# A change to a kernel

A Trainium2 kernel in raw Bass. Each change is traced through the code before it is run; then its result is given, and at the end why.

## The inputs

From the reference program:

~~~python
D_MODEL = 1024
BATCH = 1
SEQ = 512
DEPTH = 1
ATTN_HEADS = 8
ATTN_HEAD_DIM = 64
ATTN_WIDTH = ATTN_HEADS * ATTN_HEAD_DIM
IDX_HEADS = 8
IDX_DIM = 64
TOPK_MAX = 256
Q_BLOCK = 128
REL_BUCKETS = 32
REL_MAX_DISTANCE = 128
RWKV_HEADS = 8
RWKV_HEAD_DIM = 64
RWKV_WIDTH = RWKV_HEADS * RWKV_HEAD_DIM
DECAY_LORA = 64
AAA_LORA = 64
GATE_LORA = 160
FFN_HIDDEN = ((8 * D_MODEL + 3 * 256 - 1) // (3 * 256)) * 256
RMS_EPS = 1e-6
GN_EPS = 64e-5
ATTN_SPLITS = (ATTN_WIDTH, ATTN_WIDTH, ATTN_WIDTH, IDX_HEADS * IDX_DIM, IDX_DIM, IDX_HEADS)
RWKV_SPLITS = (RWKV_WIDTH, RWKV_WIDTH, RWKV_WIDTH, DECAY_LORA, AAA_LORA, GATE_LORA)
ATTN_IN = sum(ATTN_SPLITS)
RWKV_IN = sum(RWKV_SPLITS)
GATE_IN = 2 * D_MODEL
IN_WIDTH = ATTN_IN + RWKV_IN + GATE_IN
_first_inputs = first_inputs
_narrow_inputs = first_inputs
CHUNK = 64
D_RNN = 1280
RNN_HEADS = 20
RNN_HEAD_DIM = D_RNN // RNN_HEADS
CONV_WIDTH = 4
LRU_C = 8.0
D_SGU = 1024
SGU_GROUPS = 8
SGU_BLOCK = 128
N_BRANCH = 2
def setup_inputs(seed=0):
    out = dict(first_inputs(seed))
    for name, value in second_inputs(seed + 1).items():
        if name != "x":
            out[name + "_2"] = value
    for name, value in third_inputs(seed + 2).items():
        if name != "x":
            out[name + "_3"] = value
    return out
def setup_inputs(seed=0):
    import zlib
    import numpy as np
    out = dict(_drawn_inputs(seed))
    spreads = {}
    factors = {'norm_mix_g_2': 2.677,
     'lru_lambda_2': 82.104,
     'a_log_3': 2.977,
     'g_norm_mlp_3': 2.869,
     'conv_w_2': 26.448,
     'conv_b_2': 55.36,
     'lru_w_a_2': 29.344,
     'lru_b_a_2': 64.0,
     'lru_w_x_2': 25.672,
     'lru_b_x_2': 64.0,
     'w_branch_a_2': 8.0}
    for name, (base, spread) in spreads.items():
        noise = np.random.default_rng([zlib.crc32(name.encode()), seed]).standard_normal(out[name].shape)
        drawn = base * np.exp(spread * noise) if base else spread * noise
        out[name] = __import__('jax').numpy.asarray(drawn.astype(out[name].dtype))
    for name, factor in factors.items():
        out[name] = (out[name] * factor).astype(out[name].dtype)
    return out
~~~

## The kernel

This version passes the check below. Parts that the changes do not touch are left out, as marked.

~~~python
from contextlib import ExitStack
import numpy as np
import concourse.bass as bass
from concourse import mybir
F32 = mybir.dt.float32
F32R = mybir.dt.float32r
ALU = mybir.AluOpType
ACT = mybir.ActivationFunctionType
P = 128
T = 512
NT = T // P
D = 1024
DC = D // P
HD = 64
RING = 4
SLAB = DC
LOOK = 2
# ... lines 18 to 30 left out
MERGE_SLABS = {"w_merge1": [8], "w_merge2": [6, 6, 6], "w_merge3": [6, 6]}
GATES = {1: 2, 2: 2, 3: 3}
EARLY_2, EARLY_M, EARLY_L = 7, 5, 8
STAGING = 3
NREL = T + P
BUCKETS = 32
VEC = {}
# ... lines 38 to 78 left out
    for base in (0, 32):
# ... lines 80 to 92 left out
    def up(self, sem):
        self.made[sem.name] = self.made.get(sem.name, 0) + 1
        return 1
    def own(self, sem):
        return self.made[sem.name]
    def next(self, sem, k=1):
        self.seen[sem.name] = self.seen.get(sem.name, 0) + k
        return self.seen[sem.name]
def program(nc, a, out):
    ctx = ExitStack()
    with ctx:
        def twice(name, shape):
            at = nc.sbuf_base
            plain = ctx.enter_context(nc.sbuf_tensor(name, shape, F32))
            return plain, nc.alloc_sbuf_tensor_at(f"{name}_r", shape, F32R, offset=at)
        xh_at = -(-nc.sbuf_base // 32) * 32
        xh = ctx.enter_context(nc.sbuf_tensor("xh", [P, DC, T], F32R))
        xh_plain = nc.alloc_sbuf_tensor_at("xh_plain", [P, DC, T], F32, offset=xh_at)
        x_raw, xl = twice("x_raw", [P, DC, T])
        slab, slab_low = twice("slab", [P, RING, SLAB * P])
        slab_high = ctx.enter_context(nc.sbuf_tensor("slab_high", [P, RING, SLAB * P], F32R))
        staging = ctx.enter_context(nc.sbuf_tensor("staging", [P, STAGING, T], F32))
        cst = ctx.enter_context(nc.sbuf_tensor("cst", [P, NCST], F32))
        vec = ctx.enter_context(nc.sbuf_tensor("vec", [P, NVEC], F32))
# ... lines 117 to 123 left out
        def S(name):
            if name not in sems:
                sems[name] = ctx.enter_context(nc.semaphore(name))
            return sems[name]
        psum_for = {"act": S("psum_for_act"), "dve": S("psum_for_dve"),
                    "act_beside": S("beside_for_act"), "dve_beside": S("beside_for_dve")}
        evac_by = {"act": S("evac_by_act"), "dve": S("evac_by_dve"),
                   "act_beside": S("beside_by_act"), "dve_beside": S("beside_by_dve")}
        landed = [S(f"slab_landed_{i}") for i in range(RING)]
        def W(i, n=1):
            if i >= NW:
                g, k = divmod(i - NW, DC)
                return (x_raw if g else xh_plain)[:, k:k + n, :].rearrange("p c t -> p (c t)")
            return work[:, i * T:(i + n) * T]
        def W3(i, n):
            return W(i, n).rearrange("p (c t) -> p c t", c=n)
        def WR(i, n=1):
            g, k = divmod(i, GROUP)
            assert k + n <= GROUP
            return work_r[g][:, k * T:(k + n) * T]
        def plain(ap):
            return ap.bitcast(F32)
# ... lines 146 to 162 left out
        def feed_forward(up, n_up, down, parts):
            ups = [(up, n_up * sum(parts[:p]), n_up * k, DC) for p, k in enumerate(parts)]
            downs = [(f"{down}_{p}", 0, DC, k) for p, k in enumerate(parts)]
            return [ups[0]] + [x for p in range(1, len(parts)) for x in (ups[p], downs[p - 1])] + [downs[-1]]
        AHEAD_M, AHEAD_L, IN_GDN, FIRST_D = 16, 16, (16, 16), 12
        stream = [("w_in_a", 0, 32, DC), ("w_gates1", 0, 16, DC), ("w_merge1", 0, 8, 0), ("w_out1", 0, DC, DC)]
# ... lines 169 to 180 left out
        merge_slabs = MERGE_SLABS
        def ffn_stages(name, parts):
            order = [("up", 0)] + [x for p in range(1, len(parts)) for x in (("up", p), ("down", p - 1))]
            order += [("down", len(parts) - 1)]
            return [(f"{kind}{name}_{p}", p, kind == "up") for kind, p in order]
        def hidden_at(p):
# ... lines 187 to 192 stand in the diff
                if t < n + nb * DC:
                    j, g = divmod(t - n, nb)
                    return a[f"gates_{block_no}"][j, :, g * T:(g + 1) * T]
                n += nb * DC
# ... lines 197 to 207 left out
        AFTER_ATTENTION = 16
# ... lines 209 to 222 left out
        def _(pe):
            n = Count()
            handed = {"act": 0, "dve": 0, "act_beside": 0, "dve_beside": 0}
            last = [None] * 8
            slabs = [0]
            begun = S("slab_begun")
            def hand(b, who):
                handed[who] += 1
                last[b] = (evac_by[who], handed[who])
                return 1
            def mark(stage):
                handed_at[stage] = dict(handed)
            def product(b, weights, moving, start, stop):
                wh, wl = weights
                mh, ml = moving
                first = pe.matmul(bank[b][:, :], wh, mh, start=start, stop=False)
                pe.matmul(bank[b][:, :], wh, ml, start=False, stop=False)
                end = pe.matmul(bank[b][:, :], wl, mh, start=False, stop=stop)
                return first, end
            def dense(stage, n_slabs, kc, moving, whos, ready):
# ... lines 243 to 247 left out
                def some(i, count, first):
                    for j in range(count):
                        slot = (base + j) % RING
                        pe.wait_ge(S("slab_split"), i * RING + (base + j + 1))
# ... lines 252 to 254 left out
                        else:
                            pe.wait_ge(evac_by[who_of[j]], hand0[who_of[j]] + rank[j] + 1 +
                                       each[who_of[j]] * (i - 1))
                        for k in range(kc):
# ... lines 259 to 261 left out
                            one, ins = product(j, (slab_high[:, slot, at], slab_low[:, slot, at]), moving(k),
                                               k == 0, k == kc - 1)
                            if k == 0:
                                one.then_inc(begun, 1)
# ... lines 266 to 278 left out
            early = [0]
            early_blocks = [None]
            def early_gates(products):
                for _ in range(products):
                    t, k = divmod(early[0], DC)
                    b = t % 4
                    if k == 0:
                        slot = slabs[0] % RING
                        slabs[0] += 1
                        pe.wait_ge(S("slab_split"), slabs[0])
# ... lines 289 to 292 left out
                    one, ins = product(b, (slab_high[:, slot, at], slab_low[:, slot, at]), (xh[:, k, :], xl[:, k, :]),
                                       k == 0, k == DC - 1)
                    if k == 0:
                        one.then_inc(begun, 1)
# ... lines 297 to 299 left out
                    early[0] += 1
            def merge(name, nb, high, low, n_tiles):
                layout = merge_slabs[name]
                mark(name)
                for j in range(DC):
                    at, left, c = -1, 0, 0
                    for g, width in enumerate(n_tiles):
                        b = branch_bank(nb, j, g)
                        if last[b]:
                            pe.wait_ge(*last[b])
                        for k in range(width):
                            fresh = left == 0
                            if fresh:
                                at += 1
                                left, pos = layout[at], 0
                                slot = slabs[0] % RING
                                slabs[0] += 1
                                pe.wait_ge(S("slab_split"), slabs[0])
                            if j == 0:
                                pe.wait_ge(S("branch_split"), n.next(S("branch_split")))
                            col = slice(pos * P, (pos + 1) * P)
                            one, ins = product(b, (slab_high[:, slot, col], slab_low[:, slot, col]),
                                               (WR(high + c), WR(low + c)), k == 0, k == width - 1)
                            pos, left, c = pos + 1, left - 1, c + 1
# ... lines 324 to 329 stand in the diff
                for k, t in enumerate(tiles):
                    if ready is not None:
                        pe.wait_ge(ready, n.next(ready))
                    ins = pe.matmul(bank[b][:, :], lhsT, t, start=(k == 0), stop=(k == len(tiles) - 1))
                ins.then_inc(psum_for[who], hand(b, who))
                return last[b]
            def turn(parts, b, who, row=0):
# ... lines 337 to 341 left out
                ins.then_inc(psum_for[who], hand(b, who))
# ... lines 343 to 345 left out
            def entry(stage):
                high, low = entries[stage][2:4]
                mark(f"{stage}_entry")
                for j in range(RING):
                    slot = slabs[0] % RING
                    slabs[0] += 1
                    pe.wait_ge(S("slab_split"), slabs[0])
                    if last[j]:
                        pe.wait_ge(*last[j])
                    for k in range(DC):
# ... lines 356 to 360 left out
                        one, ins = product(j, (slab_high[:, slot, at], slab_low[:, slot, at]),
                                           (WR(high[k]), WR(low[k])), k == 0, k == DC - 1)
                        if k == 0:
                            one.then_inc(begun, 1)
                    ins.then_inc(psum_for["dve"], hand(j, "dve"))
# ... lines 366 to 374 left out
            def turn_start(x, first):
                pe.wait_ge(S("inverse_start"), n.next(S("inverse_start")))
                waits = []
                for hf in range(2):
                    if last[first + hf]:
                        pe.wait_ge(*last[first + hf])
# ... lines 381 to 385 left out
                    ins.then_inc(psum_for["act"], hand(first + hf, "act"))
                    waits.append([last[first + hf]])
                return waits
            def merge_levels(x, tt, am, off, waits, beside):
# ... lines 390 to 394 left out
                for lv in range(1, 7):
# ... lines 396 to 398 left out
                    for hf in halves:
# ... lines 400 to 414 left out
                        ins.then_inc(psum_for["act"], hand(4 + hf, "act"))
# ... lines 416 to 418 left out
                    for hf in halves:
                        pe.wait_ge(*products[hf])
                        if lv == 6:
# ... lines 422 to 425 left out
                            ins.then_inc(psum_for["dve"], hand(4 + hf, "dve"))
                            waits[hf].append(last[4 + hf])
                            continue
                        for b, lhs, rhs in ((6 + hf, xT, tt), (4 + hf, tt, xT)):
# ... lines 430 to 435 left out
                            ins.then_inc(psum_for["dve"], hand(b, "dve"))
# ... lines 437 to 451 left out
            for b, (at, w) in ((6, (0, T)), (7, (T, P))):
                if last[b]:
                    pe.wait_ge(*last[b])
                pe.matmul(bank[b][0:8, 0:w], W(61)[0:BUCKETS, 0:8], work[0:BUCKETS, 59 * T + at:59 * T + at + w],
                    start=True, stop=True)\
                    .then_inc(psum_for["act"], hand(b, "act"))
# ... lines 458 to 460 left out
            for h in range(8):
                if last[6 + h % 2]:
                    pe.wait_ge(*last[6 + h % 2])
                pe.matmul(bank[6 + h % 2][:, :], C("flip"), W(40 + h), start=True, stop=True)\
                    .then_inc(psum_for["act"], hand(6 + h % 2, "act"))
# ... lines 466 to 494 left out
            def values(g):
# ... lines 496 to 503 left out
                ins.then_inc(psum_for["act"], hand(7, "act"))
# ... lines 505 to 514 left out
            def low_rank(c):
# ... lines 516 to 519 left out
                pe.matmul(bank[4][:, :], wa[0:HD, s], W(28)[0:HD, :], start=True, stop=True)\
                    .then_inc(psum_for["act"], hand(4, "act"))
                if last[5]:
                    pe.wait_ge(*last[5])
                pe.matmul(bank[5][:, :], wa[HD:P, s], W(28)[HD:P, :], start=True, stop=True)\
                    .then_inc(psum_for["act"], hand(5, "act"))
# ... lines 526 to 528 left out
                pe.matmul(bank[6][:, :], g1[0:32, s], W(31)[0:32, :], start=False, stop=True)\
                    .then_inc(psum_for["act"], hand(6, "act"))
# ... lines 531 to 546 left out
            def masked_products(ch, heads):
                cs = slice(ch * P, (ch + 1) * P)
                for h in heads:
# ... lines 550 to 554 left out
                    pe.matmul(bank[b][:, 2 * P:4 * P], W(12 + h // 2)[r, cs], rhs, start=True, stop=True)\
                        .then_inc(psum_for["dve_beside"], hand(b, "dve_beside"))
# ... lines 557 to 562 left out
            def right_side(ch):
# ... lines 564 to 574 left out
                for c, par in pairs:
# ... lines 576 to 578 left out
                    if c == 3:
                        ins.then_inc(psum_for["dve_beside"], hand(par, "dve_beside"))
            def inverse_times(ch):
# ... lines 582 to 590 left out
                ins.then_inc(psum_for["act_beside"], hand(2, "act_beside"))
            def outputs(ch):
# ... lines 593 to 600 left out
                for c, par in pairs:
                    ins = pe.matmul(at(c, par), W(30)[:, cols(c, par)],
                                    W(PRODUCTS[ch % 2] + 2 * c + par)[:, 3 * P:4 * P], start=False, stop=(c == 3))
                    if c == 3:
                        ins.then_inc(psum_for["act_beside"], hand(par, "act_beside"))
            def state(ch):
# ... lines 607 to 613 left out
                ins.then_inc(psum_for["dve_beside"], hand(3, "dve_beside"))
# ... lines 615 to 633 left out
            mark("groupnorm")
            for c in range(4):
                if last[4 + c % 2]:
                    pe.wait_ge(*last[4 + c % 2])
                pe.matmul(bank[4 + c % 2][:, :], pair, W(58 + c), start=True, stop=True)\
                    .then_inc(psum_for["dve"], hand(4 + c % 2, "dve"))
# ... lines 640 to 646 stand in the diff
                    h, l = hidden_at(p)
                    if up:
                        if p == 0:
# ... lines 650 to 652 left out
                    else:
                        dense(stage, DC, parts[p], lambda k: (WR(h + k), WR(l + k)), ["dve"], S("hidden_split"))
# ... lines 655 to 659 left out
            mark("lru")
            for c in range(RC):
                for w, b in ((51, 4), (56, 5)):
                    if last[b]:
                        pe.wait_ge(*last[b])
                    pe.matmul(bank[b][:, :], W(w, 5)[:, c * P:(c + 1) * P], W(21 + c), start=True, stop=True)\
                        .then_inc(psum_for["act"], hand(b, "act"))
            early_gates(EARLY_2 * DC)
            dense("uv", 16, DC, xnk, ["act"], None)
            mark("sgu")
            pe.wait_ge(evac_by["act"], handed["act"])
# ... lines 671 to 679 left out
            for g in range(8):
# ... lines 681 to 686 left out
                ins.then_inc(psum_for["dve"], hand(b, "dve"))
# ... lines 688 to 699 left out
            for h in range(4):
# ... lines 701 to 703 left out
                pe.matmul(bank[5][:, :], sel[0:4, :], W(22)[0:4, :], start=True, stop=True)\
                    .then_inc(psum_for["dve"], hand(5, "dve"))
                for s in range(NT):
                    if last[6 + s % 2]:
                        pe.wait_ge(*last[6 + s % 2])
                    pe.matmul(bank[6 + s % 2][:, s * P:T], W(4 + h)[:, s * P:(s + 1) * P], W(h)[:, s * P:T],
                        start=True, stop=True)\
                        .then_inc(psum_for["dve"], hand(6 + s % 2, "dve"))
                if last[6]:
                    pe.wait_ge(*last[6])
                pe.matmul(bank[6][:, :], sel[0:4, :], W(24)[0:4, :], start=True, stop=True)\
                    .then_inc(psum_for["act"], hand(6, "act"))
                mark(f"floor{h}")
                pe.wait_ge(S("weights_ready"), n.next(S("weights_ready")))
                for lhs, b in ((ones, 5), (None, 4)):
# ... lines 719 to 723 left out
                    ins.then_inc(psum_for["dve"], hand(b, "dve"))
# ... lines 725 to 728 left out
                pe.matmul(bank[7][:, :], ones, W(44), start=True, stop=True).then_inc(psum_for["act"], hand(7, "act"))
            dense("in_l", 16, DC, xnk, ["act"], None)
            pe.wait_ge(S("gla_load"), n.next(S("gla_load"), 16))
            for c in range(4):
                if last[4 + c % 2]:
                    pe.wait_ge(*last[4 + c % 2])
                pe.matmul(bank[4 + c % 2][:, :], W(40)[64:80, c * P:(c + 1) * P], W(16)[64:80, :], start=True,
                    stop=True)\
                    .then_inc(psum_for["act"], hand(4 + c % 2, "act"))
# ... lines 738 to 741 left out
            def weighted_values(h):
# ... lines 743 to 749 left out
                ins.then_inc(psum_for["act"], hand(6, "act"))
            def squares_sum(h):
# ... lines 752 to 754 left out
                pe.matmul(bank[7][:, :], ones, W(42 + h % 2), start=True, stop=True)\
                    .then_inc(psum_for["act"], hand(7, "act"))
# ... lines 757 to 876 left out
        def _(sp):
# ... lines 878 to 882 left out
            begun = S("slab_begun")
            count = 0
            for name, row, slabs, blocks in stream:
                w = a[name]
                if name in merge_slabs:
                    col = 0
                    sizes = merge_slabs[name]
                    for j in range(DC):
                        col = 0
# ... lines 892 to 929 left out
        def _(act):
# ... lines 931 to 938 left out
            def steps_of(stage, n_slabs, body=None, peel=False):
# ... lines 940 to 947 left out
                first = 1 if peel else 0
# ... lines 949 to 959 left out
            early = [0, 0]
# ... lines 961 to 972 left out
            def send_gates(products, until=None):
                ready = early[1] // DC
                early[1] += products
                while early[0] < (ready if until is None else until):
                    send_gate()
# ... lines 978 to 993 left out
            def high_next():
                if to_split[0] < total_slabs:
                    high_part(to_split[0])
                to_split[0] += 1
            def x_tile(stage, c, sem, value):
                x0, _, high, low, sq = entries[stage]
# ... lines 1000 to 1100 left out
            def x_high(c):
                _, _, high, low, _ = entries["in_a"]
                act.wait_ge(S("raw_gained"), n.next(S("raw_gained")))
                act.copy(WR(high[c]), W(low[c])).then_inc(S("raw_high"), n.up(S("raw_high")))
            def x_square(c):
                x0, _, _, _, sq = entries["in_a"]
# ... lines 1107 to 1149 left out
            for h in range(8):
                act.wait_ge(psum_for["act"], n.next(psum_for["act"]))
                act.copy(W(40 + h), bank[6 + h % 2][:, :]).then_inc(S("evac_by_act"), n.up(S("evac_by_act")))
            act.wait_ge(S("qk_normed"), n.next(S("qk_normed"), 8))
            for t in range(NT):
                act.wait_ge(psum_for["act"], n.next(psum_for["act"]))
                act.copy(W(48 + t), bank[4 + t % 2][:, :]).then_inc(evac, n.up(evac))
# ... lines 1157 to 1175 left out
            def turned(g):
                i, h = steps[g]
                act.wait_ge(psum_for["act"], n.next(psum_for["act"]))
                act.copy(W(59 + g % 2)[:, 0:(i + 1) * P], bank[6][:, 0:(i + 1) * P]).then_inc(evac, n.up(evac))
                act.wait_ge(evac, n.own(evac))
            def valued(g):
# ... lines 1182 to 1184 left out
                act.copy(W(32 + h // 2)[r, i * P:(i + 1) * P], bank[7][r, 0:P]).then_inc(evac, n.up(evac))
# ... lines 1186 to 1209 left out
            def low_rank(c):
# ... lines 1211 to 1215 left out
                act.copy(W(36 + c), bank[6][:, :]).then_inc(evac, n.up(evac))
            for c in range(4):
                act.wait_ge(evac_by["dve"], handed_at["key_sums"]["dve"] + c + 1)
# ... lines 1219 to 1238 left out
            def pack_blocks(sources, packed, heads):
                for k, at in enumerate(sources):
                    o = W(packed).rearrange("p (h t) -> p h t", t=HD)[:, k * heads:(k + 1) * heads, :]
                    act.copy(o[0:HD], at[0:HD, :, 0:HD]).then_inc(S("blocks_packed"), n.up(S("blocks_packed")))
                    act.copy(o[HD:P], at[HD:P, :, HD:P]).then_inc(S("blocks_packed"), n.up(S("blocks_packed")))
            two = lambda hf: slice(hf * 256, (hf + 1) * 256)
            def start_copies(x, first):
                for hf in range(2):
                    act.wait_ge(psum_for["act"], n.next(psum_for["act"]))
                    act.copy(W(x)[:, two(hf)], bank[first + hf][:, 0:256]).then_inc(evac, n.up(evac))
            def level_copies(lv, tt):
                r = slice(HD if lv == 6 else 0, P)
                for hf in range(2):
                    act.wait_ge(psum_for["act"], n.next(psum_for["act"]))
                    act.copy(W(tt)[r, two(hf)], bank[4 + hf][r, 0:256]).then_inc(evac, n.up(evac))
            def whole_copies(xT, whole):
                for r in (slice(0, HD), slice(HD, P)):
                    act.copy(whole[r, :, r], W(xT).rearrange("p (h t) -> p h t", t=HD)[r])\
                        .then_inc(S("inverse_whole"), n.up(S("inverse_whole")))
            eight = lambda i: W(i, 2).rearrange("p (h t) -> p h t", h=8)
            for_beside, by_beside = psum_for["act_beside"], evac_by["act_beside"]
            yv = W(58, 4).rearrange("p (c t) -> p c t", c=4)
            def start_chunk(ch):
                act.wait_ge(evac_by["dve_beside"], handed_at[f"products{ch}"]["dve_beside"])
                pack_blocks([W3(PRODUCTS[ch % 2], 8)[:, :, 0:P]], PACKED[ch % 2], 8)
# ... lines 1264 to 1267 left out
            def outputs(ch):
                for par in range(2):
                    r = slice(HD * par, HD * par + HD)
# ... lines 1271 to 1276 stand in the diff
                    level_copies(lv, 52)
                    if ch and lv == 2:
# ... lines 1279 to 1284 stand in the diff
                if ch < NT - 1:
                    start_chunk(ch + 1)
                whole_copies(LEVEL_X[ch % 2] + 1, eight(WHOLE[ch % 2]))
# ... lines 1288 to 1293 stand in the diff
            for c in range(4):
                act.wait_ge(psum_for["act"], n.next(psum_for["act"]))
                act.activation(W(44 + c), bank[6 + c % 2][:, :], ACT.Ln, bias=eps[0.00064], scale=1.0 / HD)\
                    .then_inc(evac, n.up(evac))
                act.wait_ge(evac, n.own(evac))
            for c in range(4):
# ... lines 1300 to 1314 stand in the diff
                        if j:
                            act.wait_ge(evac_by["dve"], handed_at[name]["dve"] + nb * j)
                        act.dma_start(W(sg + nb * ((j + 1) % 2), nb), a[f"gates_{block_no}"][j + 1])\
                            .then_inc(S(f"gates_back_{(j + 1) % 2}"), 16)
                    act.wait_ge(S(f"gates_back_{j % 2}"), n.next(S(f"gates_back_{j % 2}"), 16))
                    act.activation(W(sg + nb * (j % 2), nb), W(sg + nb * (j % 2), nb), ACT.Sigmoid)\
                        .then_inc(S("sigmoids_ready"), n.up(S("sigmoids_ready")))
                    if j:
                        act.wait_ge(S("merged_ready"), n.next(S("merged_ready")))
                        act.copy(xh[:, j - 1, :], W(merged + j - 1))\
                            .then_inc(S("merged_high"), n.up(S("merged_high")))
# ... lines 1326 to 1333 stand in the diff
                act.activation(W(11 + q), W(11 + q), ACT.Gelu_apprx_tanh).then_inc(S("g_early"), n.up(S("g_early")))
            b0 = tiles("in_b")
            G = W3(13, RC - 2)
            def gelu(i, b):
# ... lines 1338 to 1359 left out
            send_gates(0, 16 + 1)
            for c in range(RC):
                act.activation(W(31 + c), W(31 + c), ACT.Exp, scale=SM(30 + c)).then_inc(chain, n.up(chain))
                if c == RC // 2:
                    send_gates(0, 16 + 2)
            act.wait_ge(chain, n.own(chain))
            for c in range(RC):
                act.activation(W(51 + c), W(31 + c), ACT.Square).then_inc(S("a_square"), n.up(S("a_square")))
                if c == 2:
                    send_gates(0, 16 + 3)
            send_gates(0, 16 + 4)
# ... lines 1371 to 1373 left out
            send_gates(0, 16 + EARLY_2)
# ... lines 1375 to 1395 left out
            for t in range(NT):
                for hf in range(2):
                    act.wait_ge(psum_for["act"], n.next(psum_for["act"]))
                    act.copy(W(37 + 2 * t + hf), bank[6 + hf][:, :]).then_inc(evac, n.up(evac))
# ... lines 1400 to 1404 left out
            act.dma_start(a["x_kept_2"], W3(0, DC)).then_inc(S("x_stored"), 16)
            m0 = tiles("in_m")
            for t in range(18 - RING):
# ... lines 1408 to 1411 left out
                act.copy(W(12 + t if t < 6 else t - 6), bank[t % RING][:, :]).then_inc(evac, 1)
# ... lines 1413 to 1415 left out
            act.wait_ge(evac_by["dve"], handed_at["in_m_entry"]["dve"] + RING)
# ... lines 1417 to 1429 left out
            act.copy(SM(100, 16), bank[4][:, 0:16]).then_inc(evac, n.up(evac))
            act.wait_ge(evac, n.own(evac))
            for t in range(NT):
                act.wait_ge(psum_for["act"], n.next(psum_for["act"]))
                act.copy(W(25 + t), bank[4 + t % 2][:, :]).then_inc(evac, n.up(evac))
# ... lines 1435 to 1440 left out
            for h in range(4):
# ... lines 1442 to 1446 left out
                act.copy(W(41), bank[6][:, :]).then_inc(evac, n.up(evac))
# ... lines 1448 to 1602 left out
        def _(dve):
# ... lines 1604 to 1608 left out
            def x_tile(stage, c):
                x0, _, high, low, sq = entries[stage]
# ... lines 1611 to 1633 left out
            def norm(stage, evictions):
                x0, _, _, _, sq = entries[stage]
# ... lines 1636 to 1671 left out
            def low_parts(first, high, count, has_high, done):
                for c in range(count):
                    dve.wait_ge(has_high, n.next(has_high))
                    dve.tensor_tensor(WR(first + c), W(first + c), plain(WR(high + c)), ALU.subtract)\
                        .then_inc(done, n.up(done))
                dve.wait_ge(done, n.own(done))
# ... lines 1678 to 1704 left out
            def split_hidden(p, h0, i, per, b, first=0):
                h, l = hidden_at(p)
                high, low = [dyn(WR(t, 8).rearrange("p (c t) -> p c t", c=8), i * per + (first + b)) for t in (h, l)]
                raw = dyn(W3(l, 8), i * per + (first + b))
                dve.tensor_copy(high, raw).then_inc(S("hidden_high"), 1)
                dve.wait_ge(S("hidden_high"), i * per + (h0 + b + 1))
                dve.tensor_tensor(low, raw, plain(high), ALU.subtract).then_inc(S("hidden_split"), 1)
# ... lines 1712 to 1730 left out
            def squared_up(stage, p, k):
                first = 0
                if stage in entries:
                    squared_entry(stage)
                    first = RING
                    k -= RING
                a0, h0 = handed_at[stage]["act"], hidden[0]
                low = W3(hidden_at(p)[1], 8)
                s0 = n.made.get(S("hidden_square").name, 0)
                with dve.Fori(0, k // RING) as i:
                    for b in range(RING):
                        dve.wait_ge(evac_by["act"], i * RING + (a0 + b + 1))
                        dve.tensor_tensor(dyn(low, i * RING + (first + b)), W(56 + b), W(56 + b), ALU.mult)\
                            .then_inc(S("hidden_square"), 1)
                        dve.wait_ge(S("hidden_square"), i * RING + (s0 + b + 1))
                        split_hidden(p, h0, i, RING, b, first)
                n.made[S("hidden_square").name] = s0 + k
                hidden[0] += k
            def gated_up(stage, p, k):
                first = 0
                if stage in entries:
                    gated_entry(stage)
                    first = 2
                    k -= 2
                a0, h0, base = handed_at[stage]["act"], hidden[0], handed_at[stage]["dve"]
                low = W3(hidden_at(p)[1], 8)
                with dve.Fori(0, k // 2) as i:
                    for q in range(2):
                        dve.wait_ge(evac_by["act"], i * 2 + (a0 + q + 1))
                        dve.wait_ge(psum_for["dve"], i * 2 + (base + q + 1))
                        dve.tensor_tensor(dyn(low, i * 2 + (first + q)), W(56 + q), bank[2 * q + 1][:, :], ALU.mult)\
                            .then_inc(evac, 1)
                        dve.wait_ge(evac, i * 2 + (base + q + 1))
                        split_hidden(p, h0, i, 2, q, first)
# ... lines 1765 to 1768 left out
            def tail(name, parts, up_tiles, following):
                dve.wait_ge(S("x_back"), n.next(S("x_back"), 16))
# ... lines 1771 to 1777 left out
                        residual_entering(stage, following)
            def merge(name, nb, sg, out_at, tmp):
                def merged_low(j):
# ... lines 1781 to 1791 stand in the diff
                        dve.wait_ge(evac, n.own(evac))
                        if g:
                            sig = S("merged_ready") if g == nb - 1 else chain
                            dve.tensor_tensor(W(out_at + j), W(out_at + j), W(tmp), ALU.add).then_inc(sig, n.up(sig))
                            dve.wait_ge(sig, n.own(sig))
                    if j:
                        merged_low(j - 1)
                merged_low(DC - 1)
            def inverse_start(sources, xT, heads):
# ... lines 1801 to 1808 left out
                dve.tensor_tensor(o, C("block_ident").unsqueeze(1).broadcast_to([P, 8, HD]), o, ALU.subtract)\
# ... lines 1810 to 1812 left out
            def level_update(x):
                for hf in range(2):
                    for t, b in ((x, 6 + hf), (x + 1, 4 + hf)):
                        dve.wait_ge(psum_for["dve"], n.next(psum_for["dve"]))
                        dve.tensor_tensor(W(t)[:, two_of(hf)], W(t)[:, two_of(hf)], bank[b][:, 0:256], ALU.subtract)\
# ... lines 1818 to 1824 left out
            for col, val in ((300, 1e-6), (301, 64e-6), (302, 64e-5), (303, 1.0), (304, 15 * LN2)):
                dve.memset(SM(col), val).then_inc(chain, n.up(chain))
# ... lines 1827 to 1829 left out
            col = lambda name: vec[:, VEC[name][0]:VEC[name][0] + DC]
            dve.tensor_tensor(SM(270, DC), col("fin2"), col("mix3"), ALU.mult).then_inc(chain, n.up(chain))
            for p in range(DC // 2):
                x0, _, high, low, _ = entries["in_a"]
# ... lines 1834 to 1859 left out
            for i in range(1, NT):
                w = (i + 1) * P
                sc = work[:, mask_at[i]:mask_at[i] + w]
                for h in range(8):
                    k += 1
                    dve.wait_ge(evac_by["act"], handed_at["scores"]["act"] + k)
# ... lines 1866 to 1934 left out
            for c in range(4):
                dve.wait_ge(evac_by["act"], handed_at["rwkv"]["act"] + 3 * c + 2)
# ... lines 1937 to 1978 left out
            for_beside, by_beside = psum_for["dve_beside"], evac_by["dve_beside"]
# ... lines 1980 to 1985 left out
            def start_chunk(ch):
                dve.wait_ge(by_beside, n.own(by_beside))
                inverse_start([W3(PRODUCTS[ch % 2], 8)[:, :, 0:P]], LEVEL_X[ch % 2] + 1, 8)
# ... lines 1989 to 1994 left out
            def state(ch):
# ... lines 1996 to 2001 left out
                    dve.tensor_tensor(s3, s3, u3, ALU.add).then_inc(by_beside, n.up(by_beside))
                dve.wait_ge(by_beside, n.own(by_beside))
                dve.tensor_tensor(s3, s3, gg, ALU.mult).then_inc(S("state_ready"), n.up(S("state_ready")))
# ... lines 2005 to 2010 stand in the diff
                        level_update(LEVEL_X[ch % 2])
                    if ch and lv == 1:
                        right_side()
                    if ch and lv == 4:
# ... lines 2015 to 2020 stand in the diff
                coupling_block(eight(WHOLE[ch % 2]))
            right_side()
            for c in range(4):
# ... lines 2024 to 2027 left out
            for c in range(4):
                dve.wait_ge(S("y_rstd"), n.next(S("y_rstd")))
                dve.scalar_tensor_tensor(W(58 + c), W(58 + c), V("lnw", c), W(44 + c), ALU.mult, ALU.mult)\
                    .then_inc(chain, n.up(chain))
                dve.wait_ge(chain, n.own(chain))
# ... lines 2033 to 2042 stand in the diff
            dve.wait_ge(S("x_stored"), 16)
            xr = work[:, 0:RC * 515].rearrange("p (c t) -> p c t", c=RC)
            norm("in_b", scaled(lambda j: W(11 + j // 2) if j % 2 else xr[:, j // 2, 3:515]))
            dve.memset(xr[:, :, 0:3], 0.0).then_inc(chain, n.up(chain))
# ... lines 2047 to 2093 left out
            for c in range(RC):
                dve.wait_ge(evac_by["act"], handed_at["lru"]["act"] + 2 * c + 2)
# ... lines 2096 to 2161 left out
            dve.wait_ge(evac_by["act"], handed_at["c_turned"]["act"])
# ... lines 2163 to 2389 left out
        def _(pool):
# ... lines 2391 to 2394 left out
            def low_parts(n_slabs):
                s0 = done[0]
                n_slabs = min(n_slabs, total_slabs - s0)
                whole, rest = divmod(n_slabs, RING)
                def some(i, count):
                    for j in range(count):
                        slot = (s0 + j) % RING
                        pool.wait_ge(S("slab_high"), i * RING + (s0 + j + 1))
                        pool.tensor_tensor(slab_low[:, slot, :], slab[:, slot, :], plain(slab_high[:, slot, :]),
                                           ALU.subtract).then_inc(S("slab_split"), 1)
                if whole:
                    with pool.Fori(0, whole) as i:
                        some(i, RING)
                if rest:
                    some(whole, rest)
                done[0] += n_slabs
# ... lines 2411 to 2432 left out
            early = [0, 0, 0]
# ... lines 2434 to 2472 left out
            early = [AFTER_ATTENTION] + [AFTER_ATTENTION * DC] * 2
            low_parts(16 - AFTER_ATTENTION)
            early = [16] + [16 * DC] * 2
# ... lines 2476 to 2505 left out
            early = [0, 0, 0]
# ... lines 2507 to 2540 left out
def arrays_of(i):
# ... lines 2542 to 2609 left out
    plain = [_tile(w, slice(c * P, (c + 1) * P)) for c in range(16)]
# ... lines 2611 to 2621 left out
def build(nc, shapes):
    a = {k: nc.dram_tensor(f"in_{k}", s, F32, kind="ExternalInput").ap() for k, s in shapes.items()}
    a["scratch"] = nc.dram_tensor("bias_scratch", (8, NREL), F32, kind="Internal").ap()
    for k, nb in GATES.items():
        a[f"gates_{k}"] = nc.dram_tensor(f"gates_{k}", (DC, P, nb * T), F32, kind="Internal").ap()
# ... lines 2627 to 2639 left out
~~~

## The check

Each version is built for the chip and then run in the instruction-level simulator with its race detector on. The run must end, and the outputs must be finite and agree with the reference within bounds. A version can fail by a data race, a semaphore race, a deadlock, NaN or inf, wrong values, a read of memory that it has not written, or a refusal by the build. The simulator fills memory that was never written with NaN and refuses most reads of bytes that still belong to an earlier tile. The race detector takes semaphore waits and drains, with what follows from them, as order. Queue order serves between TensorE's matmuls and transposes, except in the row-tile case below; on another engine it does not order a compute instruction's write after an earlier compute instruction's read, whatever the distance. It also counts as data races, when nothing orders them, two engines on one PSUM bank and 32-partition quadrant, reads included; two matmuls from different row tiles of one tiling mode into one bank and quadrant; and two Pool instructions in which different Q7 cores both read or both write the same 16 partitions, the cores being counted from each operand's start partition. A wait on an engine's compute instruction covers its earlier compute instructions. Most reads of SBUF or PSUM bytes last written under another tensor's name are refused, padding included.

## Change 1, to the kernel above

~~~diff
--- before.py
+++ after.py
@@ -187,6 +187,12 @@
             return HIDDEN + 16 * (p % 2), HIDDEN + 16 * (p % 2) + 8
         def branch_bank(nb, j, g):
             return (nb * j + g) % 4
+        AHEAD_1 = 4
+        MERGE_1 = [(j, g) for g in range(2) for j in range(AHEAD_1)] + \
+                  [(j, g) for j in range(AHEAD_1, DC) for g in range(2)]
+        HIGH_1 = [48, 49, 50, 51, 20, 21, 22, 23]
+        def merge_1_bank(j, g):
+            return 4 * g + j % 4
         def gate_place(t):
             n = 0
             for block_no, nb in GATES.items():
@@ -324,6 +330,28 @@
                             if fresh:
                                 one.then_inc(begun, 1)
                         ins.then_inc(psum_for["dve"], hand(b, "dve"))
+            def merge_1(low):
+                mark("w_merge1")
+                base, slots = handed["dve"], {}
+                for j, g in MERGE_1:
+                    b = merge_1_bank(j, g)
+                    if last[b]:
+                        pe.wait_ge(*last[b])
+                    if g == 0:
+                        slots[j] = slabs[0] % RING
+                        slabs[0] += 1
+                        pe.wait_ge(S("slab_split"), slabs[0])
+                    for k in range(4):
+                        if j == 0:
+                            pe.wait_ge(S("branch_split"), n.next(S("branch_split")))
+                        c = 4 * g + k
+                        col = slice(c * P, (c + 1) * P)
+                        one, ins = product(b, (slab_high[:, slots[j], col], slab_low[:, slots[j], col]),
+                                           (WR(HIGH_1[c]), WR(low + c)), k == 0, k == 3)
+                        if c == 4:
+                            one.then_inc(begun, 1)
+                    ins.then_inc(psum_for["dve"], hand(b, "dve"))
+                    last[b] = (evac_by["dve"], base + 2 * j + g + 1)
             def sum_tiles(tiles, b, who, lhsT, ready=None):
                 if last[b]:
                     pe.wait_ge(*last[b])
@@ -640,7 +668,7 @@
             for c in range(4):
                 sum_tiles([W(40 + c)], 6 + c % 2, "act", pair, S("y_square"))
             early_gates(16 * DC - early[0])
-            merge("w_merge1", 2, 16, 32, [4, 4])
+            merge_1(32)
             def tail(name, low, parts, whos):
                 dense(f"out{name}", DC, DC, lambda k: (xh[:, k, :], WR(low + k)), ["dve"], S("merged_split"))
                 for stage, p, up in ffn_stages(name, parts):
@@ -1271,6 +1299,12 @@
                     act.wait_ge(for_beside, n.next(for_beside))
                     act.copy(yv[r, :, ch * P:(ch + 1) * P], bank[par][r, :].rearrange("p (c t) -> p c t", c=4))\
                         .then_inc(by_beside, n.up(by_beside))
+            def gates_back(block_no, sg, x_from):
+                for s in range(STAGING):
+                    act.wait_ge(S(f"gate_stored_{s}"), 16 * ((early[0] - s + STAGING - 1) // STAGING))
+                act.dma_start(W(sg, GATES[block_no]), a[f"gates_{block_no}"][0]).then_inc(S("gates_back_0"), 16)
+                act.dma_start(W3(0, DC), x_from).then_inc(S("x_back"), 16)
+            send_gates(0, 16)
             start_chunk(0)
             for ch in range(NT):
                 for lv in range(1, 7):
@@ -1279,6 +1313,12 @@
                         inverse_times()
                     if ch and lv == 3:
                         outputs(ch - 1)
+                    if ch == NT - 1 and lv == 4:
+                        for c in range(4):
+                            act.copy(WR(HIGH_1[c]), W(32 + c)).then_inc(S("branch_high"), n.up(S("branch_high")))
+                    if ch == NT - 1 and lv == 5:
+                        for _ in range(AHEAD_1 - LOOK):
+                            high_next()
                 for dst, b in ((28, 0), (29, 1), (30, 2)):
                     act.wait_ge(for_beside, n.next(for_beside))
                     act.copy(W(dst), bank[b][:, :]).then_inc(by_beside, n.up(by_beside))
@@ -1288,6 +1328,7 @@
             inverse_times()
             outputs(NT - 1)
             act.wait_ge(by_beside, n.own(by_beside))
+            gates_back(1, 8, a["x"])
             for c in range(4):
                 act.wait_ge(evac_by["dve"], handed_at["groupnorm"]["dve"] + c + 1)
                 act.activation(W(40 + c), W(58 + c), ACT.Square).then_inc(S("y_square"), n.up(S("y_square")))
@@ -1300,15 +1341,17 @@
                 act.activation(W(44 + c), W(44 + c), ACT.Exp, scale=-0.5).then_inc(S("y_rstd"), n.up(S("y_rstd")))
             def merge(name, block_no, sg, high, low, n_branch, x_from, merged):
                 nb = GATES[block_no]
-                act.wait_ge(S("branches_ready"), n.next(S("branches_ready")))
-                for s in range(STAGING):
-                    act.wait_ge(S(f"gate_stored_{s}"), 16 * ((early[0] - s + STAGING - 1) // STAGING))
-                act.dma_start(W(sg, nb), a[f"gates_{block_no}"][0]).then_inc(S("gates_back_0"), 16)
-                act.dma_start(W3(0, DC), x_from).then_inc(S("x_back"), 16)
-                for c in range(n_branch):
-                    act.copy(WR(high + c), W(low + c)).then_inc(S("branch_high"), n.up(S("branch_high")))
+                if block_no == 1:
+                    for c in range(4, 8):
+                        act.wait_ge(S("branches_ready"), n.next(S("branches_ready")))
+                        act.copy(WR(HIGH_1[c]), W(low + c)).then_inc(S("branch_high"), n.up(S("branch_high")))
+                else:
+                    act.wait_ge(S("branches_ready"), n.next(S("branches_ready")))
+                    gates_back(block_no, sg, x_from)
+                    for c in range(n_branch):
+                        act.copy(WR(high + c), W(low + c)).then_inc(S("branch_high"), n.up(S("branch_high")))
                 for j in range(DC):
-                    for _ in merge_slabs[name]:
+                    for _ in merge_slabs[name] if block_no > 1 or j >= AHEAD_1 - LOOK else ():
                         high_part(to_split[0])
                         to_split[0] += 1
                     if j + 1 < DC:
@@ -1326,8 +1369,7 @@
                 act.wait_ge(S("merged_ready"), n.next(S("merged_ready")))
                 act.copy(xh[:, DC - 1, :], W(merged + DC - 1))\
                     .then_inc(S("merged_high"), n.up(S("merged_high")))
-            send_gates(0, 16)
-            merge("w_merge1", 1, 8, 16, 32, 8, a["x"], 40)
+            merge("w_merge1", 1, 8, None, 32, 8, None, 40)
             tail("1", PARTS1, silu_up, "in_b", a["x_kept_1"])
             for q in range(2):
                 act.wait_ge(evac_by["dve"], handed_at["in_b_entry"]["dve"] + 2 * q + 2)
@@ -1781,11 +1823,13 @@
                     dve.wait_ge(S("merged_high"), n.next(S("merged_high")))
                     dve.tensor_tensor(WR(out_at + j), W(out_at + j), plain(xh[:, j, :]), ALU.subtract)\
                         .then_inc(S("merged_split"), n.up(S("merged_split")))
+                base = n.next(psum_for["dve"], nb * DC) - nb * DC
                 for j in range(DC):
                     dve.wait_ge(S("sigmoids_ready"), n.next(S("sigmoids_ready")))
                     for g in range(nb):
-                        dve.wait_ge(psum_for["dve"], n.next(psum_for["dve"]))
-                        b = branch_bank(nb, j, g)
+                        first = name == "w_merge1"
+                        dve.wait_ge(psum_for["dve"], base + (MERGE_1.index((j, g)) if first else nb * j + g) + 1)
+                        b = merge_1_bank(j, g) if first else branch_bank(nb, j, g)
                         o = W(out_at + j) if g == 0 else W(tmp)
                         dve.tensor_tensor(o, W(sg + nb * (j % 2) + g), bank[b][:, :], ALU.mult)\
                             .then_inc(evac, n.up(evac))
@@ -2005,6 +2049,10 @@
                 dve.wait_ge(S("state_ready"), n.own(S("state_ready")))
             masked_products(0, range(8))
             start_chunk(0)
+            def branch_low(c):
+                dve.wait_ge(S("branch_high"), n.next(S("branch_high")))
+                dve.tensor_tensor(WR(32 + c), W(32 + c), plain(WR(HIGH_1[c])), ALU.subtract)\
+                    .then_inc(S("branch_split"), n.up(S("branch_split")))
             for ch in range(NT):
                 for lv in range(1, 7):
                     if lv < 6:
@@ -2015,6 +2063,9 @@
                         state(ch - 1)
                     if ch < NT - 1 and lv in HEADS_IN:
                         masked_products(ch + 1, HEADS_IN[lv])
+                    if ch == NT - 1 and lv == 5:
+                        for c in range(4):
+                            branch_low(c)
                 if ch < NT - 1:
                     start_chunk(ch + 1)
                 dve.wait_ge(evac, n.own(evac))
@@ -2033,10 +2084,12 @@
                 dve.scalar_tensor_tensor(W(58 + c), W(58 + c), V("lnb", c), W(16 + c), ALU.add, ALU.add)\
                     .then_inc(chain, n.up(chain))
                 dve.wait_ge(chain, n.own(chain))
-                sig = S("branches_ready") if c == 3 else chain
-                dve.tensor_tensor(W(36 + c), W(58 + c), W(36 + c), ALU.mult).then_inc(sig, n.up(sig))
-                dve.wait_ge(sig, n.own(sig))
-            low_parts(32, 16, 8, S("branch_high"), S("branch_split"))
+                dve.tensor_tensor(W(36 + c), W(58 + c), W(36 + c), ALU.mult)\
+                    .then_inc(S("branches_ready"), n.up(S("branches_ready")))
+                dve.wait_ge(S("branches_ready"), n.own(S("branches_ready")))
+                if c:
+                    branch_low(4 + c - 1)
+            branch_low(7)
             merge("w_merge1", 2, 8, 40, 12)
             tail("1", PARTS1, gated_up, "in_b")
             dve.memset(SM(312), 0.0).then_inc(S("x_ready"), n.up(S("x_ready")))
~~~

### Trace

1. Hunks in order.
- Constants: `AHEAD_1 = 4`, an order list `MERGE_1`, tile list `HIGH_1`, and `merge_1_bank` = 4g + j%4, over all eight banks.
- PE: `merge_1`, which takes slabs at g == 0, raises `slab_begun` at c == 4 and rewrites `last[b]`. The call `merge("w_merge1", ...)` becomes `merge_1(32)`.
- ACT: `gates_back` is split out. `send_gates(0, 16)` moves before `start_chunk(0)`. In the last chunk, four `branch_high` copies come at lv 4 and two `high_next()` at lv 5. `gates_back(1, 8, ...)` comes before the groupnorm squares.
- ACT `merge`: for block 1, copies c = 4..7 one by one on `branches_ready`, and `high_part` only for j >= 2.
- DVE: `base` and `MERGE_1.index` for the `psum_for` waits, `branch_low`, four calls of it at lv 5, four around groupnorm, and `branches_ready` raised four times.

2. PE order by hand. `MERGE_1` = (0,0),(1,0),(2,0),(3,0),(0,1),(1,1),(2,1),(3,1),(4,0),(4,1),...,(7,1), 16 entries. Banks are 0,1,2,3,4,5,6,7, then 0,4,1,5,2,6,3,7. The second use, (4,0), waits on `last[0]`, which is `base + 2*0 + 0 + 1`. DVE evacuates j-major, so (0,0) raises `evac` to base+1. (7,1), bank 7, waits for (3,1) = base+8, the eighth evacuation. `handed` still goes up through `hand`, so later counts hold. The rewritten `last` matches DVE's order.

3. DVE's `psum_for` waits: does `base` plus the index match the PE increments? `n.next(sem, 16) - 16` is the count before the merge. (0,0) waits base+1, (0,1) index 4 waits base+5, (1,0) base+2, and (7,1) base+16. PE raises the semaphore once per entry in that order. A wait on base+5 is met only by the fifth entry. Matched, and `merge_1_bank` names the same bank on both sides.

4. `branch_split`: PE waits at j == 0 only, four at (0,0) and four at (0,1). DVE raises it in order c = 0..7: four at lv 5, then `branch_low(4 + c - 1)` for c = 1..3, then `branch_low(7)`. (1,0) reads c = 0..3, already waited for. `branch_low(c)` waits on `branch_high`, whose first four come from ACT at lv 4 and whose last four each follow one `branches_ready`. DVE raises `branches_ready` for c before `branch_low(4+c-1)`, so there is no cycle there.

5. Slab ring. PE takes a slab per j at g == 0: `slots[j] = slabs[0] % RING`, then `pe.wait_ge(S("slab_split"), slabs[0])`. Let s0 be the zero-based index of the first merge slab. The first four entries wait for `slab_split` at s0+1, s0+2, s0+3, s0+4. So all four ring slots must hold merge slabs before (0,1) starts. `begun` is raised only `if c == 4`, that is, at (j,1), k = 0. Before (0,1), `slab_begun` stands at s0, from the slabs before the merge, each of which raised it once at its first product.

6. What does the loader need to refill a slot? Its wait line is among those left out (878 to 929), but it takes `begun = S("slab_begun")`. The increment sits on `one`, the first matmul of a slab, after which that slab is still read by many more. So slab n-4 is known to be finished only when the next slab, n-3, has begun, which is a count of n-2. A lower count would let a DMA overwrite `slab` (the bytes of `slab_low`) while later matmuls of slab n-4 read it, and the passing code would then be a race. The Trainium skill's page on TensorE says matmuls start and complete in program order, so this use of the next slab's start is sound. No other release of a slab shows in the printed lines.

7. With n = s0+3, the load needs `slab_begun` >= s0+1, which is the start of slab s0 as counted. That increment sits at (0,1), behind (3,0) in PE's queue. (3,0) waits for `slab_split` >= s0+4, which Pool raises after `slab_high` of slab s0+3, which ACT writes after that slab lands. So the load of slab s0+3 waits for (0,1), (0,1) waits for (3,0), and (3,0) waits for the load: a closed cycle. Slab s0+2 needs only count s0, which is met, so a lead of three would not close it. In the old `merge` the increment came at the first product of each slab, and the wait for slab s0+3 came after slabs s0 to s0+2 had begun.

8. It is met even earlier. At `ch == NT - 1 and lv == 5`, ACT runs `high_next()` twice. With LOOK = 2 slabs already split ahead (s0 and s0+1), these are s0+2 and s0+3. The second needs slab s0+3 to have landed, and `slab_begun` is stuck at s0 while PE is still in the chunk. ACT blocks there and never reaches `level_copies` for lv 6. PE needs those evacuations before it can reach `merge_1`. So PE waits for ACT, ACT for SP, and SP for PE. Can the last gate slab free its slot by itself? Its own begin was already counted at k == 0, and no further increment follows.

9. `send_gates(0, 16)` before chunk 0: does PE make all 16 gate tiles by then? `AFTER_ATTENTION = 16` and Pool's `low_parts(16 - AFTER_ATTENTION)` = 0 say all gates are done after attention, so `early_gates(16 * DC - early[0])` does nothing. No second cycle shows here.

10. New tiles: `HIGH_1` uses 48..51 at lv 4 of the last chunk and 20..23 after groupnorm. Who last read those bytes is largely in left-out lines. The copies lie inside one `work_r` group each and are ordinary SBUF copies on ACT. `gates_back` writes tiles 0..7 and 8..9 after `outputs(NT - 1)`; the last readers of those tiles are likewise not all printed. Nothing printed shows a conflict.

11. Weighing. Bank order, counts and branch splits hold. The fault is the lead of four slabs on a ring of four, with the release delayed to g == 1: the fourth slab cannot be loaded until a product queued behind it has run. This happens on every schedule, so a hang is forecast. The doubt rests on the unprinted SP wait. Races over tiles 48..51 are only possible and would come later than or beside a stop that is certain.

Verdict before the run: it deadlocks (chance of passing: 10 in 100).

### Result

The version deadlocked.

~~~text
DeadlockException: Deadlock detected!
simulate(): machine quiescent with 54 timeline(s) still parked — deadlock:
  core 0 I-14156: parked on SemWait { wait: SyncWait { sync_type: semaphore, id: 112, ant_name: Some("slab_begun"), wait_mode: sem_ge_imm, wait_value: Some(49), wait_reg: None }, receive_overhead_ns: 0 }
  core 0 I-16232: parked on SemWait { wait: SyncWait { sync_type: semaphore, id: 111, ant_name: Some("slab_landed_3"), wait_mode: sem_ge_imm, wait_value: Some(208), wait_reg: None }, receive_overhead_ns: 8 }
  core 0 I-20038: parked on SemWait { wait: SyncWait { sync_type: semaphore, id: 101, ant_name: Some("psum_for_dve"), wait_mode: sem_ge_imm, wait_value: Some(132), wait_reg: None }, receive_overhead_ns: 7 }
[cut]
~~~

## Trying a fix

Steps 7 and 8 found it. The first line's `slab_begun` >= 49 is the refill release for slab 51, whose landing is `slab_landed_3` 208 = 13 * 16, so s0 = 48. `AHEAD_1 = 4` is the fault; three needs only 48 and also shortens the `high_next()` lead.

~~~diff
--- before.py
+++ after.py
@@ -188,5 +188,5 @@
         def branch_bank(nb, j, g):
             return (nb * j + g) % 4
-        AHEAD_1 = 4
+        AHEAD_1 = 3
         MERGE_1 = [(j, g) for g in range(2) for j in range(AHEAD_1)] + \
                   [(j, g) for j in range(AHEAD_1, DC) for g in range(2)]
~~~

Slab 50 needs count 48, reached before the merge. ACT then splits 1 + 7 = 8 slabs; its part for slab 51 comes at j == 1, after the copies that (0,1) needs. (3,0) now follows (0,1), (1,1) and (2,1). Banks, `MERGE_1.index` and `last` follow the new order. The risk left is a race or stale tile under 48 to 51, 20 to 23 or the early gate load, whose earlier users are partly unprinted. Chance of passing: 77 in 100.

The patched version passed the check.

The pass confirms that a lead of three ends the deadlock, and no new fault showed in the check; the patched version was not run on a chip. The patch cures the fault and adds no wait. It gives up one early product, (3,0), and one `high_next()` in the last chunk. The release at `c == 4` stays, so a lead of four would bring the cycle back. That lead would need two other edits: the first merge slab's increment at its first product (0,0), which already shows the slab before it finished, and ACT's second `high_next()` moved out of the last chunk.

## Why change 1 failed

In a ring of `RING` slots, the load of slab n waits for the start of slab n-3, a count of n-2. While the first slab's increment waits for g == 1, at most three slabs can be opened ahead of it. Before the change each slab was begun and finished in turn, and ACT's split-ahead was `LOOK = 2`.

By the code, these are real semaphore waits in a cycle, so a chip would hang too (not run).

The trace in hindsight. The forecast was right. Step 8 decided it: ACT's second `high_next()` in the last chunk is met before the cycle of step 7. One clause of step 11 is off: ACT's copies into tiles 48..51 stand at lv 4, ahead of its stop at lv 5, so a race with earlier readers of those tiles would have come before the stop, not later.

Step 6 inferred the loader's condition, whose line is left out; the printed wait value agrees with it. Steps 9 and 10 leaned on left-out lines too. The patched version keeps the early `send_gates(0, 16)`, the `HIGH_1` copies and `gates_back`, and it passed, which settles those doubts for the check.

To carry over. When a loop over a slot ring is reordered so that several slabs are open at once, compute for each look-ahead load the release count it needs, and check that neither the engine that raises the count, nor any engine whose progress that instruction depends on, must wait for that load first. Do this for the consumer's queue and for every helper that splits slabs early.
